# Norm-gain load split into an early and a late DMA, and the cross-attention head-output matmuls regrouped by PSUM bank

A Trainium2 kernel in raw Bass, reviewed for correctness before it was run.

## The reference

~~~python
import jax, jax.numpy as jnp
from jax import lax
import numpy as np
D_MODEL = 2048
BATCH = 1
SEQ = 256
DEPTH = 1
CHUNK = 64
N_MEM = 256
MIX_WIDTH = D_MODEL
W_A = MIX_WIDTH // 2
G_A = 8
GA_DIM = W_A // G_A
SGU_BLOCK = 128
W_B = MIX_WIDTH - W_A
H_B = 8
DH_B = W_B // H_B
Q_BLOCK = 128
X_HEADS = 4
X_DH = D_MODEL // X_HEADS
D_FF = 5632
EPS = 1e-6
kernel_name = "hybrid_sgu_stickbreak_macaron_block"
def rmsnorm(x, g):
    xf = x.astype(jnp.float32)
    y = xf * lax.rsqrt(jnp.mean(xf * xf, axis=-1, keepdims=True) + EPS)
    return (y * g.astype(jnp.float32)).astype(x.dtype)
def layernorm(x, g, b):
    xf = x.astype(jnp.float32)
    mu = jnp.mean(xf, axis=-1, keepdims=True)
    var = jnp.mean(jnp.square(xf - mu), axis=-1, keepdims=True)
    y = (xf - mu) * lax.rsqrt(var + EPS)
    return (y * g.astype(jnp.float32) + b.astype(jnp.float32)).astype(x.dtype)
def swiglu(x, w_in, w_out):
    gate, up = jnp.split(x @ w_in, 2, axis=-1)
    return (jax.nn.silu(gate) * up) @ w_out
def spatial_gating_unit(za, ln_g, ln_b, w_s, b_s):
    bsz, seq, _ = za.shape
    u, v = jnp.split(za, 2, axis=-1)
    v = layernorm(v.reshape(bsz, seq, G_A, GA_DIM),
                  ln_g.reshape(G_A, GA_DIM), ln_b.reshape(G_A, GA_DIM))
    v = v.reshape(bsz, seq // SGU_BLOCK, SGU_BLOCK, G_A, GA_DIM)
    cidx = jnp.arange(SGU_BLOCK) // CHUNK
    mask = cidx[None, :] <= cidx[:, None]
    w = jnp.where(mask[None], w_s, jnp.zeros((), w_s.dtype))
    mixed = jnp.einsum('gts,bnsgc->bntgc', w, v) + b_s.T[:, :, None]
    return u * mixed.reshape(bsz, seq, W_A)
def stick_breaking_attention(q, k, v):
    seq = q.shape[1]
    q = q * (DH_B ** -0.5)
    outs = []
    for i in range(seq // Q_BLOCK):
        end = (i + 1) * Q_BLOCK
        q_blk = q[:, i * Q_BLOCK:end]
        k_pre, v_pre = k[:, :end], v[:, :end]
        z = jnp.einsum('bqhd,bkhd->bhqk', q_blk, k_pre).astype(jnp.float32)
        t_pos = i * Q_BLOCK + jnp.arange(Q_BLOCK)
        s_pos = jnp.arange(end)
        causal = s_pos[None, :] < t_pos[:, None]
        log_beta = jax.nn.log_sigmoid(z)
        log_1m = jnp.where(causal, jax.nn.log_sigmoid(-z), 0.0)
        rest = lax.cumsum(log_1m, axis=3, reverse=True) - log_1m
        a = jnp.where(causal, jnp.exp(log_beta + rest), 0.0)
        outs.append(jnp.einsum('bhqk,bkhd->bqhd', a.astype(v.dtype), v_pre))
    return jnp.concatenate(outs, axis=1)
def memory_cross_attention(xn, memn, w_cq, w_ckv, w_co):
    bsz, seq, _ = xn.shape
    q = (xn @ w_cq).reshape(bsz, seq, X_HEADS, X_DH) * (X_DH ** -0.5)
    k, v = jnp.split(memn @ w_ckv, 2, axis=-1)
    k = k.reshape(bsz, N_MEM, X_HEADS, X_DH)
    v = v.reshape(bsz, N_MEM, X_HEADS, X_DH)
    s = jnp.einsum('bshd,bmhd->bhsm', q, k).astype(jnp.float32)
    p = jax.nn.softmax(s, axis=-1).astype(v.dtype)
    o = jnp.einsum('bhsm,bmhd->bshd', p, v).reshape(bsz, seq, D_MODEL)
    return o @ w_co
def setup_inputs(seed: int = 0) -> dict:
    key = jax.random.key(seed)
    ks = jax.random.split(key, 32)
    f32 = jnp.float32
    def w(k, shape, fan_in):
        return jax.random.normal(k, shape, f32) * (fan_in ** -0.5)
    def gain(k, shape):
        return 1.0 + 0.05 * jax.random.normal(k, shape, f32)
    L = DEPTH
    return {
        "x": jax.random.normal(ks[0], (BATCH, SEQ, D_MODEL), f32),
        "mem": jax.random.normal(ks[1], (BATCH, N_MEM, D_MODEL), f32),
        "ffn1_norm": gain(ks[2], (L, D_MODEL)),
        "ffn1_w_in": w(ks[3], (L, D_MODEL, 2 * D_FF), D_MODEL),
        "ffn1_w_out": w(ks[4], (L, D_FF, D_MODEL), D_FF),
        "mix_norm": gain(ks[5], (L, D_MODEL)),
        "w_mix_in": w(ks[6], (L, D_MODEL, 2 * W_A + 3 * W_B), D_MODEL),
        "ln_v_gain": gain(ks[7], (L, W_A)),
        "ln_v_bias": 0.02 * jax.random.normal(ks[8], (L, W_A), f32),
        "spatial_w": w(ks[9], (L, G_A, SGU_BLOCK, SGU_BLOCK), SGU_BLOCK),
        "spatial_b": 1.0 + 0.1 * jax.random.normal(ks[10], (L, G_A, SGU_BLOCK), f32),
        "gnorm_a": gain(ks[11], (L, W_A)),
        "gnorm_b": gain(ks[12], (L, W_B)),
        "w_mix_out": w(ks[13], (L, MIX_WIDTH, D_MODEL), MIX_WIDTH),
        "cross_norm": gain(ks[14], (L, D_MODEL)),
        "mem_norm": gain(ks[15], (L, D_MODEL)),
        "w_cq": w(ks[16], (L, D_MODEL, D_MODEL), D_MODEL),
        "w_ckv": w(ks[17], (L, D_MODEL, 2 * D_MODEL), D_MODEL),
        "w_co": w(ks[18], (L, D_MODEL, D_MODEL), D_MODEL),
        "ffn2_norm": gain(ks[19], (L, D_MODEL)),
        "ffn2_w_in": w(ks[20], (L, D_MODEL, 2 * D_FF), D_MODEL),
        "ffn2_w_out": w(ks[21], (L, D_FF, D_MODEL), D_FF),
        "final_norm": gain(ks[22], (D_MODEL,)),
    }
def reference(x, mem, ffn1_norm, ffn1_w_in, ffn1_w_out, mix_norm, w_mix_in,
              ln_v_gain, ln_v_bias, spatial_w, spatial_b, gnorm_a, gnorm_b,
              w_mix_out, cross_norm, mem_norm, w_cq, w_ckv, w_co,
              ffn2_norm, ffn2_w_in, ffn2_w_out, final_norm):
    bsz, seq, _ = x.shape
    h = x
    for l in range(DEPTH):
        h = h + 0.5 * swiglu(rmsnorm(h, ffn1_norm[l]), ffn1_w_in[l], ffn1_w_out[l])
        z = rmsnorm(h, mix_norm[l]) @ w_mix_in[l]
        za = jax.nn.gelu(z[..., :2 * W_A])
        q, k, v = jnp.split(z[..., 2 * W_A:], 3, axis=-1)
        y_a = spatial_gating_unit(za, ln_v_gain[l], ln_v_bias[l], spatial_w[l], spatial_b[l])
        y_b = stick_breaking_attention(q.reshape(bsz, seq, H_B, DH_B),
                                       k.reshape(bsz, seq, H_B, DH_B),
                                       v.reshape(bsz, seq, H_B, DH_B)).reshape(bsz, seq, W_B)
        y = jnp.concatenate([rmsnorm(y_a, gnorm_a[l]), rmsnorm(y_b, gnorm_b[l])], axis=-1)
        h = h + y @ w_mix_out[l]
        h = h + memory_cross_attention(rmsnorm(h, cross_norm[l]), rmsnorm(mem, mem_norm[l]),
                                       w_cq[l], w_ckv[l], w_co[l])
        h = h + 0.5 * swiglu(rmsnorm(h, ffn2_norm[l]), ffn2_w_in[l], ffn2_w_out[l])
    return rmsnorm(h, final_norm)
_drawn_inputs = setup_inputs
def setup_inputs(seed=0):
    import zlib
    import numpy as np
    out = dict(_drawn_inputs(seed))
    spreads = {}
    factors = {'ln_v_gain': 3.582,
     'ln_v_bias': 8.0,
     'cross_norm': 8.0,
     'mem_norm': 8.0,
     'ffn2_norm': 4.025}
    for name, (base, spread) in spreads.items():
        noise = np.random.default_rng([zlib.crc32(name.encode()), seed]).standard_normal(out[name].shape)
        drawn = base * np.exp(spread * noise) if base else spread * noise
        out[name] = __import__('jax').numpy.asarray(drawn.astype(out[name].dtype))
    for name, factor in factors.items():
        out[name] = (out[name] * factor).astype(out[name].dtype)
    return out
~~~

## The kernel before

This version passed the check below.

Parts that the change does not touch are left out, as marked.

~~~python
from contextlib import ExitStack
import concourse.bass as bass
from concourse import mybir
from concourse.alu_op_type import AluOpType as ALU
P = 128
D = 2048
TOK = 256
FF = 5632
W_GROUP = 1024
HEADS_B = 8
EPS = 1e-6
CH = 512
NT = TOK // P
UK = 2
RING = 4
DC = D // CH
KT = D // P
U8 = KT // UK
FKT = FF // P
U22 = FKT // UK
WARM = 8
FJ = FF // CH
OUT_SCALE = float(D) ** -0.5
FFN1_IN = 0
FFN1_OUT = FFN1_IN + 2 * FJ * U8
MIX_IN = FFN1_OUT + DC * U22
CKV = MIX_IN + 10 * U8
MIX_OUT = CKV + 2 * DC * U8
CQ = MIX_OUT + DC * U8
CO = CQ + DC * U8
FFN2_IN = CO + DC * U8
FFN2_OUT = FFN2_IN + 2 * FJ * U8
UNITS = FFN2_OUT + DC * U22
MIX_COLS = [1024, 1536, 0, 512, 2048, 3072, 2560, 3584, 4096, 4608]
CKV_COLS = [D + CH * c for c in range(DC)] + [CH * c for c in range(DC)]
FILLS = [("x", U8), ("hid1", FJ), ("h1", DC), ("ya0", 1), ("ya1", 1), ("yb0", 1), ("yb1", 1),
         ("h2", DC)] + [(f"cq{k}", 1) for k in range(DC)] + [("h3", DC), ("hid2", FJ)]
PE_FILLS = [("h2", 1)]
TURNS = [("hid1", FJ), ("h1", DC), ("qk", 4), ("ya0", 1), ("ya1", 1), ("ck0", 1), ("yb0", 1),
         ("ck1", 1), ("yb1", 1), ("ck2", 1), ("ck3", 1), ("h2", DC - 1)] + [(f"cq{k}", 1) for k in range(DC)] + [
         ("h3", DC), ("hid2", FJ)]
AUX = ["sgu0", "sgu1"]
for _j in range(4):
    AUX += [f"z{_j}", f"cum{_j}", f"av{_j}"]
AUX += ["s0", "pt0", "o0", "s1", "pt1", "o1", "s2", "pt2", "o2", "s3", "pt3", "o3"]
STATS = ["x", "h1", "ln0", "ln1", "mem", "ya", "yb", "h2", "h3", "out0", "out1"]
SQUARES = [("x", DC), ("h1", DC), ("mem", DC), ("ya", 2), ("yb", 2), ("h2", DC), ("h3", DC),
           ("out", DC - 1)]
GAIN_ROWS = [("ffn1_norm", 16), ("mix_norm", 16), ("gnorm_a", 8), ("gnorm_b", 8), ("cross_norm", 16),
             ("mem_norm", 16), ("ffn2_norm", 16), ("spatial_b", 8)]
GAIN_AT = {}
for _name, _rows in GAIN_ROWS:
    GAIN_AT[_name] = sum(r for _, r in GAIN_ROWS[:len(GAIN_AT)])
N_GAINS = sum(r for _, r in GAIN_ROWS)
STAGED = [("qk", 4), ("ck", DC), ("cq", DC)]
RESIDUAL = [("x", 1), ("h1", DC), ("h2", DC), ("h3", DC), ("out", DC)]
VALUES = [("bv", 2), ("cv", DC)]
def number(order, name, k=0):
    n = 0
    for other, count in order:
        if other == name:
            return n + k
        n += count
    raise KeyError(name)
def split_number(name, k=0):
    return number(FILLS, name, k)
Y_FILLS = ["ya0", "ya1", "yb0", "yb1"]
Y_AT = [(0, 4), (1, 4), (6, 4), (7, 4)]
MEM_AT = [(1, 6), (3, 2), (4, 2), (5, 0)]
H3_AT = [(2, 7), (3, 1), (4, 1)]
Y_GAINS = [GAIN_AT["gnorm_a"], GAIN_AT["gnorm_a"] + 4, GAIN_AT["gnorm_b"], GAIN_AT["gnorm_b"] + 4]
FIRST_PAIR = ([(side, u) for u in range(5) for side in range(2)] + [(0, u) for u in range(5, U8)]
              + [(1, u) for u in range(5, U8)])
X_AT = [FIRST_PAIR.index((0, u)) for u in range(U8)]
HALVED = 3
HEAD_PAIR = ([(0, u) for u in range(U8 - 2)] + [(1, u) for u in range(5)] + [(0, u) for u in range(U8 - 2, U8)]
             + [(1, u) for u in range(5, U8)])
HEAD_END = HEAD_PAIR.index((0, U8 - 1)) + 1
LAST_HALVED = 3
OUT_DVE = [slice(0, 256), slice(256, 2 * CH), slice(3 * CH, D)]
CO_PAIR = [(c, 2 * head + i) for heads in ((0, 1), (2,), (3,)) for c in range(2) for head in heads
# ... lines 82 to 93 left out
def encoder_block(nc, x, x_cols, mem, mem_cols, first_cols, ws_cols, ffn1_w_in, ffn1_w_out, w_mix_in,
# ... lines 95 to 98 left out
    ACT = mybir.ActivationFunctionType
    AX = mybir.AxisListType.X
    ctx = ExitStack()
    with ctx:
        def sb(name, shape, dt=f32, scope=ctx):
            return scope.enter_context(nc.sbuf_tensor(name, shape, dt))
        def sem(name):
            return ctx.enter_context(nc.semaphore(name))
        def stat(name):
            return STATS.index(name)
        arrived = sb("arrived", [P, N_GAINS + CH])
        gains, junk = arrived[:, 0:N_GAINS], arrived[:, N_GAINS:N_GAINS + CH]
        first_x = junk[:, 0:TOK]
        minus_half = sb("minus_half", [P, 8])
        sq = sb("sq", [P, stat("out0"), NT, DC])
# ... lines 114 to 146 left out
        with ExitStack() as region:
# ... lines 148 to 164 left out
            with ExitStack() as inner:
                q_hi = sb("q_hi", [P, 4, TOK], f32r, inner)
                q_lo = sb("q_lo", [P, 4, TOK], f32r, inner)
                prob = sb("prob", [P, NT, TOK], f32, inner)
                p_hi = sb("p_hi", [P, NT, TOK], f32r, inner)
                p_lo = sb("p_lo", [P, NT, TOK], f32r, inner)
                k_lo = sb("k_lo", [P, 4, TOK], f32r, inner)
                v_lo = sb("v_lo", [P, NT, CH], f32r, inner)
        mem_k = qk_t
        xs = memq[:].rearrange("p t n -> p (t n)").rearrange("p (b n) -> p b n", n=P)
        bounce = nc.dram_tensor("bounce", (sum(n for _, n in TURNS), TOK, CH), f32, kind="Internal").ap()
        mem_v = uv
        def k_hi(head):
            return a_hi[:, 4 * head:4 * head + 4]
        def v_hi(head):
            return a_lo[:, 4 * head:4 * head + 4].rearrange("p (m b) n -> p m (b n)", m=NT)
        final_gain = row_gain[:].rearrange("p a n -> p (a n)").rearrange("p (a n) -> p a n", a=1)
        acc = ctx.enter_context(nc.psum_tensor("acc", [P, 2 * NT, CH], f32))
        tp = ctx.enter_context(nc.psum_tensor("tp", [P, 4, TOK], f32))
        aux = ctx.enter_context(nc.psum_tensor("aux", [P, 2, CH], f32))
        aux4 = aux[:].rearrange("p a (b n) -> p (a b) n", b=2)
        w_loaded = [sem(f"w_loaded{r}") for r in range(RING)]
        w_hi_done = sem("w_hi_done")
# ... lines 188 to 192 left out
        turned = sem("turned")
        t_hi = sem("t_hi")
        t_read = sem("t_read")
        aux_full = sem("aux_full")
        aux_read = sem("aux_read")
        o_hi = sem("o_hi")
        x_in = [sem(f"x_in{q}") for q in range(DC)]
        first_x_hi = sem("first_x_hi")
        first_w_in = [sem(f"first_w_in{p}") for p in range(HALVED)]
        first_hi = sem("first_hi")
        first_lo = sem("first_lo")
        x_t_in = [sem(f"x_t_in{u}") for u in range(U8)]
        mem_t_in = [sem(f"mem_t_in{q}") for q in range(DC)]
        mem_hi = sem("mem_hi")
        mem_lo = sem("mem_lo")
        gains_in = sem("gains_in")
        ln_in = sem("ln_in")
        ws_in = sem("ws_in")
        mem_in = sem("mem_in")
        fin_in = sem("fin_in")
        ones_set = sem("ones_set")
        consts = sem("consts")
        silu_done = sem("silu_done")
        hid_done = sem("hid_done")
        staged = sem("staged")
        gelu_done = sem("gelu_done")
        val_done = sem("val_done")
        res_done = sem("res_done")
        sq_done = sem("sq_done")
        half_squared = sem("half_squared")
        stat_in = sem("stat_in")
        stat_out = sem("stat_out")
# ... lines 225 to 268 left out
        def _(eng):
            def load(w, index, first, u, after_long=False, wait=True):
# ... lines 271 to 276 left out
                eng.dma_start(raw[:, u % RING].rearrange("p k n -> p (k n)"),
                              w[bass.ds(index, 1)].rearrange("a p n -> p (a n)")
                              ).then_inc(w_loaded[u % RING], 16)
            def send(turn, src, ready, count):
                eng.wait_ge(ready, count)
                eng.dma_start(bounce[bass.ds(turn, 1)].rearrange("a (t p) n -> p (a t) n", p=P), src
                              ).then_inc(sent, 16)
            def fetch(turn, first=False):
# ... lines 285 to 307 left out
            def load_x_t(u):
                eng.dma_start(x_t[:, UK * u:UK * u + UK], x_cols[:, UK * u:UK * u + UK]
                              ).then_inc(x_t_in[u], 16)
            def load_x(q):
                eng.dma_start(h[:, :, q * CH:(q + 1) * CH],
                              x[0, :, q * CH:(q + 1) * CH].rearrange("(t p) n -> p t n", p=P)
                              ).then_inc(x_in[q], 16)
            def ffn_in(w, base, hid, late=None, last=None):
                if base == FFN1_IN:
                    for p in range(2 * U8):
                        if p and p in X_AT:
                            load_x_t(X_AT.index(p))
                        load(w, p, base, p, wait=p >= RING)
                        if 6 <= p < 6 + DC:
                            load_x(p - 6)
                else:
                    chunk(w, 0, base, late=late, last=last)
                    chunk(w, U8, base + U8, before=last)
                with eng.Fori(1, FJ) as j:
                    chunk(w, 2 * U8 * j, base + 2 * U8 * j)
                    chunk(w, 2 * U8 * j + U8, base + 2 * U8 * j + U8, first=base == FFN1_IN,
                          late=(number(TURNS, hid) - 1 + j, stage[:], hid_done, silus[base] + j))
            silus = {FFN1_IN: 0, FFN2_IN: FJ}
            def ffn_out(w, base, hid, in_base, name):
                for u in range(U22):
                    if u == U8:
                        send(number(TURNS, hid, FJ - 1), stage[:], hid_done, silus[in_base] + FJ)
                    if u == U8 + 2:
                        fetch(number(TURNS, hid, FJ - 1))
                    load(w, u, base, u)
                with eng.Fori(1, DC) as n:
# ... lines 339 to 478 left out
        def _(eng):
# ... lines 480 to 484 left out
            def split(base, n, u, length=U8, after_long=False, wait=True):
                loads = slot_loads(base, u % RING) + u // RING + rate(u, length) * n
                eng.wait_ge(w_loaded[u % RING], 16 * loads + 16)
                if wait:
                    eng.wait_ge(w_used, base + length * n + (u - ring_distance(u, after_long) + 1))
                eng.activation(w_hi[:, u % RING], raw[:, u % RING], ACT.Copy).then_inc(w_hi_done, 1)
            def fill_hi(ready, count, dst, gain=None):
                eng.wait_ge(ready, count)
                if gain is None:
                    eng.activation(dst, tp[:], ACT.Copy).then_inc(t_hi, 1)
                    return
                for i in range(4):
                    last = eng.activation(dst[:, i], tp[:, i], ACT.Copy,
                                          scale=gains[:, bass.ds(gain + i, 1)])
                last.then_inc(t_hi, 1)
            def x_hi(u):
                eng.wait_ge(x_t_in[u], 16)
                for k in range(UK * u, UK * u + UK):
                    last = eng.activation(a_hi[:, k], x_t[:, k], ACT.Copy,
                                          scale=gains[:, GAIN_AT["ffn1_norm"] + k:
                                                      GAIN_AT["ffn1_norm"] + k + 1])
                last.then_inc(t_hi, 1)
            def mem_part_hi(q):
                eng.wait_ge(mem_t_in[q], 16)
                for k in range(4 * q, 4 * q + 4):
                    last = eng.activation(b_hi[:, k], mem_t[:, k], ACT.Copy,
                                          scale=gains[:, GAIN_AT["mem_norm"] + k:
                                                      GAIN_AT["mem_norm"] + k + 1])
                last.then_inc(mem_hi, 1)
            def squares(name, n, src):
                if name != "x" or n > 0:
                    eng.wait_ge(sq_done, number(SQUARES, name) + n)
                for t in range(NT):
                    sums = out_sq[:, t, 1:] if name == "out" else sq[:, stat(name), t]
                    if t:
                        eng.wait_ge(half_squared, number(SQUARES, name) + n + 1)
                    eng.activation(junk[:], src[:, t], ACT.Square, scale=OUT_SCALE if name == "out" else 1.0,
                                   accum_out=sums[:, bass.ds(n, 1)]
                                   ).then_inc((half_squared, sq_done)[t], 1)
# ... lines 524 to 526 left out
            def to_stage(first, acc_at, rs, free, count):
                eng.wait_ge(w_used, first + U8)
                eng.wait_ge(free, count)
                for t in range(NT):
                    last = eng.activation(stage[:, t], acc[:, NT * acc_at + t], ACT.Copy,
                                          scale=rstd[:, stat(rs), t:t + 1])
                last.then_inc(staged, 1)
            def ffn_in(base, rs, first, hid, first_hi):
# ... lines 535 to 537 left out
                def silu(gate_used):
                    eng.wait_ge(stat_out, stat(rs) + 1)
                    eng.wait_ge(w_used, gate_used)
                    for t in range(NT):
                        last = eng.activation(stage[:, t], acc[:, t], ACT.Silu,
                                              scale=rstd[:, stat(rs), t:t + 1])
                    last.then_inc(silu_done, 1)
                def up(j, hid_dst=None):
# ... lines 546 to 559 left out
                    up(j, hid_hi[:, bass.ds(4 * j - 4 - KT, 4), :])
            def ffn_out(base, hid, name, h_hi, gain):
                for u in range(U22):
                    split(base, 0, u, U22)
                    if u == U8 + 1:
                        fill_hi(turned, number(TURNS, hid, FJ - 1) + 1, hid_hi[:, FKT - KT - 4:FKT - KT])
                with eng.Fori(1, DC) as n:
                    for u in range(U22):
                        split(base, n, u, U22, after_long=True)
                        if u == 4:
                            eng.wait_ge(res_done, number(RESIDUAL, name) + n)
                            squares(name, n - 1, stage[:])
                        if u == U8 + 1 and h_hi is not None:
                            fill_hi(turned, number(TURNS, name) + n,
                                    h_hi[:, bass.ds(4 * n - 4, 4), :], gain - 4 + 4 * n)
            eng.dma_start(arrived[:, 0:N_GAINS + TOK], first_cols[:]).then_inc(gains_in, 16)
            eng.dma_start(x_t[:, 1], x_cols[:, 1]).then_inc(x_t_in[0], 16)
            eng.wait_ge(ones_set, 1)
            eng.activation(nmax[:, 0:1], ones[:, 0:1], ACT.Copy).then_inc(act_self, 1)
            steps[0] += 1
            def first_pair_of_x(silu):
                for p in range(2 * U8):
                    if p == 0:
                        eng.wait_ge(first_w_in[0], 16)
                        eng.activation(w_hi[:, 0, 0], raw[:, 0, 0], ACT.Copy).then_inc(first_hi, 1)
                        eng.wait_ge(gains_in, 16)
                        eng.wait_ge(x_t_in[0], 16)
                        eng.activation(a_hi[:, 1], x_t[:, 1], ACT.Copy, scale=gains[:, 1:2]).then_inc(t_hi, 1)
                        eng.wait_ge(w_loaded[0], 16)
                        eng.activation(w_hi[:, 0, 1], raw[:, 0, 1], ACT.Copy).then_inc(w_hi_done, 1)
                        continue
                    if p in X_AT:
                        x_hi(X_AT.index(p))
                    if p < HALVED:
                        eng.wait_ge(first_w_in[p], 16)
                        eng.activation(w_hi[:, p, 0], raw[:, p, 0], ACT.Copy).then_inc(first_hi, 1)
                        eng.wait_ge(w_loaded[p], 16)
                        eng.activation(w_hi[:, p, 1], raw[:, p, 1], ACT.Copy).then_inc(w_hi_done, 1)
                        continue
                    split(FFN1_IN, p // U8, p % U8, wait=p >= RING)
                    if 10 <= p < 10 + DC:
                        q = p - 10
                        eng.wait_ge(x_in[q], 16)
                        squares("x", q, h[:, :, q * CH:(q + 1) * CH])
                silu(FFN1_IN + FIRST_PAIR.index((0, U8 - 1)) + 1)
            ffn_in(FFN1_IN, "x", first_pair_of_x, "hid1", b_hi)
            ffn_out(FFN1_OUT, "hid1", "h1", a_hi, GAIN_AT["mix_norm"])
            def gelu(c, done):
                eng.wait_ge(w_used, done)
                for t in range(NT):
                    last = eng.activation(uv[:, t, MIX_COLS[c]:MIX_COLS[c] + CH], acc[:, NT * (c % 2) + t],
                                          ACT.Gelu_apprx_tanh, scale=rstd[:, stat("h1"), t:t + 1])
                last.then_inc(gelu_done, 1)
            for c in range(10):
                first = MIX_IN + U8 * c
                for u in range(U8):
                    split(MIX_IN, c, u, after_long=c == 0)
                    if u == 0 and c == 2:
                        eng.wait_ge(stat_out, stat("h1") + 1)
                        gelu(0, MIX_IN + HEAD_END)
                    if u == 1 and 2 <= c <= 5:
                        mem_part_hi(c - 2)
                    if u == 0 and c == 4:
                        eng.wait_ge(ws_done, 1)
                        eng.activation(ws_hi[:], ws_t[:], ACT.Copy).then_inc(ws_hi_done, 1)
                    if u == 4 and 4 <= c <= 5:
                        half = c - 4
# ... lines 627 to 629 left out
                        at = W_GROUP + half * CH
                        eng.activation(gv_hi[:], uv[:, :, at:at + CH], ACT.Copy).then_inc(gv_hi_done, 1)
                    if u == 6 and 5 <= c <= 6:
                        eng.wait_ge(ya_done, c - 4)
# ... lines 634 to 646 left out
                    if u == 2 and c == 1:
                        fill_hi(turned, number(TURNS, "h1", 3) + 1, a_hi[:, 3 * 4:4 * 4],
                                GAIN_AT["mix_norm"] + 3 * 4)
            for c in range(2 * DC):
                first = CKV + U8 * c
                for u in range(U8):
# ... lines 653 to 655 left out
                    if u == 0 and c == 0:
                        eng.activation(tri_r[:], tri[:], ACT.Copy).then_inc(sums_ready, 1)
                        eng.activation(ones_r[:], ones[:], ACT.Copy).then_inc(sums_ready, 1)
                    if u == 1 and 1 <= c <= 4:
                        eng.wait_ge(ex_done, c)
                        eng.activation(ex[:], ex[:], ACT.Exp).then_inc(exp_done, 1)
                    if (c, u) in Y_AT:
                        q = Y_AT.index((c, u))
                        fill_hi(turned, number(TURNS, Y_FILLS[q]) + 1, a_hi[:, 4 * q:4 * q + 4], Y_GAINS[q])
                    if u == 2 and c == 3:
                        eng.wait_ge(yb_done, 2)
# ... lines 667 to 676 left out
                    if u == 6 and c < 4:
                        eng.wait_ge(sp_masked, c + 1)
                        eng.activation(sp_hi[:], sp[:], ACT.Copy).then_inc(sp_hi_done, 1)
                    if u == 5 and c == 4:
                        eng.wait_ge(yb_done, 4)
# ... lines 682 to 700 left out
            def keys_hi(head):
                eng.wait_ge(w_used, CQ)
                eng.wait_ge(turned, number(TURNS, f"ck{head}") + 1)
                eng.activation(k_hi(head), mem_k[:, 4 * head:4 * head + 4], ACT.Copy).then_inc(k_hi_done, 1)
            def values_hi(head):
                eng.wait_ge(w_used, CQ)
# ... lines 707 to 713 left out
            def prob_t_hi(head):
                eng.wait_ge(aux_full, AUX.index(f"pt{head}") + 1)
                eng.activation(p_hi[:], aux4[:, 2:4], ACT.Copy).then_inc(p_hi_done, 1)
            def head_out_hi(head):
                eng.wait_ge(aux_full, AUX.index(f"o{head}") + 1)
                eng.activation(a_hi[:, 4 * head:4 * head + 4], aux4, ACT.Copy).then_inc(o_hi, 1)
            for c in range(DC):
                for u in range(U8):
# ... lines 722 to 799 left out
            for n in range(DC):
# ... lines 801 to 803 left out
                eng.activation(h[:, 0, n * CH:(n + 1) * CH], src, ACT.Copy,
                               scale=rstd[:, stat("out0"), 0:1]).then_inc(out_act, 1)
            last_square(1, 2, slice(0, CH // 2))
            eng.wait_ge(out_rstd, 2)
# ... lines 808 to 811 left out
        def _(eng):
# ... lines 813 to 821 left out
            def fill_lo(split_fill, dst, hi, gain=None):
                eng.wait_ge(t_hi, split_fill + 1)
                if gain is None:
                    eng.tensor_tensor(dst, tp[:], hi.bitcast(f32), ALU.subtract).then_inc(t_read, 1)
# ... lines 826 to 831 left out
            def x_lo(u):
                eng.wait_ge(t_hi, split_number("x", u) + 1)
                for k in range(UK * u, UK * u + UK):
                    g = GAIN_AT["ffn1_norm"] + k
# ... lines 836 to 851 left out
            def turn_fill(name, n, k):
                eng.wait_ge(t_read, number(FILLS, name) + n)
                turn(k, tp[:])
            def residual(done, acc_at, n, scale=1.0):
                eng.wait_ge(w_used, done)
                cols = h[:, :, bass.ds(CH * n, CH)]
                eng.scalar_tensor_tensor(out=cols, in0=acc[:, bass.ds(NT * acc_at, NT), :], scalar=scale,
                                         in1=cols, op0=ALU.mult, op1=ALU.add).then_inc(res_done, 1)
            def mean_square(name, quarters, width):
                eng.wait_ge(sq_done, number(SQUARES, name, quarters - 1) + 1)
# ... lines 862 to 903 left out
            def ffn_out(base, hidden, hid, name, hi, lo, gain):
# ... lines 905 to 915 left out
                with eng.Fori(1, DC) as n:
                    for u in range(U22):
                        split(u, base + U22 * n + u)
                        if u == 3:
# ... lines 920 to 924 left out
                            eng.scalar_tensor_tensor(
                                out=stage[:], in0=acc[:, bass.ds(NT * ((n - 1) % 2), NT), :], scalar=0.5,
                                in1=h[:, :, bass.ds(CH * n - CH, CH)], op0=ALU.mult, op1=ALU.add
                                ).then_inc(res_done, 1)
                        if u == 5:
                            eng.wait_ge(res_done, number(RESIDUAL, name) + n)
                            cols = h[:, :, bass.ds(CH * n - CH, CH)]
                            if hi is not None:
                                eng.tensor_scalar(cols, stage[:], 1.0, None, ALU.mult)
                            for t in range(NT if hi is None else 0):
                                eng.tensor_tensor(cols[:, t:t + 1], stage[:, t:t + 1],
                                                  final_gain[:, :, bass.ds(CH * n - CH, CH)], ALU.mult)
                        if u == U8 and hi is not None:
                            turn_fill(name, n - 1, number(TURNS, name) - 1 + n)
                        if u == U8 + 1 and hi is not None:
                            fill_lo(split_number(name) - 1 + n, lo[:, bass.ds(4 * n - 4, 4), :],
                                    hi[:, bass.ds(4 * n - 4, 4), :], gain - 4 + 4 * n)
            eng.wait_ge(gains_in, 16)
            eng.sem_inc(res_done, 1)
            def first_pair_of_x():
                for p in range(2 * U8):
                    if p == 0:
                        eng.tensor_scalar(a_hi[:, 0], first_x, gains[:, 0:1], None, ALU.mult
                                          ).then_inc(first_x_hi, 1)
                        for k, src, ready in ((0, first_x, first_x_hi), (1, x_t[:, 1], t_hi)):
                            eng.wait_ge(ready, 1)
                            eng.scalar_tensor_tensor(
                                out=a_lo[:, k], in0=src, scalar=gains[:, k:k + 1],
                                in1=a_hi[:, k].bitcast(f32), op0=ALU.mult, op1=ALU.subtract
                                ).then_inc((first_lo, t_read)[k], 1)
                            eng.wait_ge((first_hi, w_hi_done)[k], 1)
                            eng.tensor_tensor(w_lo[:, 0, k], raw[:, 0, k], w_hi[:, 0, k].bitcast(f32),
                                              ALU.subtract).then_inc((first_lo, w_lo_done)[k], 1)
                        continue
                    if p in X_AT:
                        x_lo(X_AT.index(p))
                    if p < HALVED:
                        eng.wait_ge(first_hi, 1 + p)
                        eng.tensor_tensor(w_lo[:, p, 0], raw[:, p, 0], w_hi[:, p, 0].bitcast(f32),
                                          ALU.subtract).then_inc(first_lo, 1)
                        eng.wait_ge(w_hi_done, p + 1)
                        eng.tensor_tensor(w_lo[:, p, 1], raw[:, p, 1], w_hi[:, p, 1].bitcast(f32),
                                          ALU.subtract).then_inc(w_lo_done, 1)
                        continue
                    split(p, p)
                    if p == 10 + DC:
                        mean_square("x", DC, D)
            hidden = ffn_in(FFN1_IN, "x", first_pair_of_x, "hid1", b_hi, b_lo)
            ffn_out(FFN1_OUT, hidden, "hid1", "h1", a_hi, a_lo, GAIN_AT["mix_norm"])
            def normalise_v(half):
                v = uv[:, :, W_GROUP + half * CH:W_GROUP + (half + 1) * CH]
                k = stat(f"ln{half}")
                eng.wait_ge(gelu_done, half + 1)
                for t in range(NT):
                    for g in range(4):
                        last = eng.bn_stats(out=bn[:, 4 * t + g], in_=v[:, t, g * P:(g + 1) * P])
                chain(last)
                for i in range(8):
                    last = eng.bn_aggr(out=mv[:, i], in_=bn[:, i])
                chain(last)
                eng.tensor_scalar(tot[:, k, 0:8], mv[:, :, 1], 1.0, EPS, ALU.mult, ALU.add
                                  ).then_inc(stat_in, 1)
            def apply_v(half):
                v = uv[:, :, W_GROUP + half * CH:W_GROUP + (half + 1) * CH]
                k = stat(f"ln{half}")
                eng.wait_ge(stat_out, k + 1)
                for t in range(NT):
                    for g in range(4):
                        i = 4 * t + g
                        grp = v[:, t, g * P:(g + 1) * P]
                        last = eng.tensor_scalar(grp, grp, mv[:, i, 0:1], rstd[:, k, i:i + 1],
                                                 ALU.subtract, ALU.mult)
                last.then_inc(v_norm, 1)
            def gate_half(half):
                eng.wait_ge(aux_full, AUX.index(f"sgu{half}") + 1)
                eng.wait_ge(gelu_done, 3 + half)
                for g in range(4):
                    u = uv[:, :, (4 * half + g) * P:(4 * half + g + 1) * P]
                    m = aux4[:, g].rearrange("p (t c) -> p t c", t=NT)
                    at = GAIN_AT["spatial_b"] + 4 * half + g
                    last = eng.scalar_tensor_tensor(out=u, in0=m, scalar=gains[:, at:at + 1], in1=u,
                                                    op0=ALU.add, op1=ALU.mult)
                chain(last)
                eng.sem_inc(ya_done, 1)
                eng.sem_inc(aux_read, 1)
            for c in range(10):
                first = MIX_IN + U8 * c
                for u in range(U8):
# ... lines 1013 to 1027 left out
                    if u == 6 and c == 7:
                        eng.wait_ge(stat_out, stat("ya") + 1)
                        for t in range(NT):
                            y = uv[:, t, 0:W_GROUP]
                            last = eng.tensor_scalar(y, y, rstd[:, stat("ya"), t:t + 1], None, ALU.mult)
                        last.then_inc(ya_done, 1)
                    if u == 4 and c == 5:
# ... lines 1035 to 1143 left out
            def row_maxima(head):
                eng.wait_ge(aux_full, AUX.index(f"s{head}") + 1)
                chain(eng.tensor_reduce(out=nmax[:], in_=aux4[:, 0:NT], axis=AX, op=ALU.max))
                eng.tensor_scalar(nmax[:], nmax[:], -float(CH) ** -0.5, None, ALU.mult).then_inc(nmax_done, 1)
            def normalise(head):
                eng.wait_ge(prob_exp, head + 1)
# ... lines 1150 to 1165 left out
            def values_lo(head):
# ... lines 1167 to 1169 left out
                eng.tensor_tensor(v_lo[:], mem_v[:, :, CH * head:CH * head + CH],
                                  v_hi(head).bitcast(f32), ALU.subtract).then_inc(v_lo_done, 1)
            def head_out_lo(head):
                eng.wait_ge(o_hi, head + 1)
# ... lines 1174 to 1295 left out
        def _(eng):
# ... lines 1297 to 1401 left out
            def first_pair_of_x():
                by_part(0, [0], (first_x_hi, 1), (first_hi, 1), (first_lo, 1), (first_lo, 2))
                by_part(0, [1], (t_hi, 1), (w_hi_done, 1), (t_read, 1), (w_lo_done, 1)).then_inc(w_used, 1)
                for p in range(1, 2 * U8):
                    side, u = FIRST_PAIR[p]
# ... lines 1407 to 1453 left out
            for c in range(2 * DC):
# ... lines 1455 to 1459 left out
                for u in range(U8):
# ... lines 1461 to 1487 left out
                    if u == 7 and c < 4:
# ... lines 1489 to 1492 left out
                        for a in range(2):
                            head = slice((2 * c + a) * P, (2 * c + a + 1) * P)
                            eng.matmul(mixed[:, a, 0], ex[:, a, 0:P], vb[:, 0, head], start=True,
                                       stop=True)
# ... lines 1497 to 1501 left out
            for c in range(DC):
# ... lines 1503 to 1507 left out
                for u in range(U8):
                    if c == 0 and u % 2 == 0:
                        eng.wait_ge(t_read, number(FILLS, Y_FILLS[u // 2]) + 1)
                    unit_d(first, u, a_hi, a_lo, c % 2)
            def scores(head):
                eng.wait_ge(t_hi, split_number(f"cq{head}") + 1)
                eng.wait_ge(k_lo_done, head + 1)
                eng.wait_ge(aux_read, AUX.index(f"s{head}"))
                for t in range(NT):
                    rows = slice(t * P, (t + 1) * P)
                    for k in range(4):
                        eng.matmul(aux4[:, t], q_hi[:, k, rows], k_hi(head)[:, k], start=k == 0, stop=False)
                        eng.matmul(aux4[:, t], q_hi[:, k, rows], k_lo[:, k], start=False, stop=False)
                    if t == 0:
                        eng.wait_ge(t_read, number(FILLS, f"cq{head}") + 1)
                    for k in range(4):
                        last = eng.matmul(aux4[:, t], q_lo[:, k, rows], k_hi(head)[:, k], start=False,
                                          stop=k == 3)
                last.then_inc(aux_full, 1)
            def transpose_probs(head):
                eng.wait_ge(prob_done, head + 1)
                for m in range(NT):
                    for t in range(NT):
                        last = eng.transpose(aux4[:, 2 + m, t * P:(t + 1) * P],
                                             prob[:, t, m * P:(m + 1) * P], ident[:])
                last.then_inc(aux_full, 1)
            def head_out(head):
                eng.wait_ge(aux_read, AUX.index(f"pt{head}"))
                eng.wait_ge(p_hi_done, head + 1)
                eng.wait_ge(v_lo_done, head + 1)
                for k in range(4):
                    cols = slice(k * P, (k + 1) * P)
                    for m in range(NT):
                        eng.matmul(aux4[:, k], v_hi(head)[:, m, cols], p_hi[:, m], start=m == 0, stop=False)
                        eng.matmul(aux4[:, k], v_lo[:, m, cols], p_hi[:, m], start=False, stop=False)
                    if k == 0:
                        eng.wait_ge(aux_read, AUX.index(f"o{head}"))
                    for m in range(NT):
                        last = eng.matmul(aux4[:, k], v_hi(head)[:, m, cols], p_lo[:, m], start=False,
                                          stop=m == NT - 1)
                last.then_inc(aux_full, 1)
            for c in range(DC):
                first = CQ + U8 * c
                if c < 2:
                    eng.wait_ge(res_done, number(RESIDUAL, "h2", 2 + c) + 1)
                else:
                    eng.wait_ge(staged, number(STAGED, "cq", c - 2) + 1)
                for u in range(U8):
                    if c == 0 and u % 2 == 0:
                        eng.wait_ge(t_read, number(FILLS, "h2", u // 2) + 1)
                    unit_d(first, u, b_hi, b_lo, c % 2)
                    if u == 2 and c == 0:
                        fill_h("h2", "h2", DC - 1)
                    if u == 1 and c >= 2:
                        transpose_probs(c - 2)
# ... lines 1563 to 1567 left out
            for pos, (c, u) in enumerate(CO_PAIR):
# ... lines 1569 to 1572 left out
                products(CO + pos, pos % RING,
                         lambda i: (a_hi[:, UK * u + i], a_lo[:, UK * u + i]), c, u == 0, u == U8 - 1)
                if pos % U8 == 1:
                    transpose_probs(2 + pos // U8)
# ... lines 1577 to 1580 left out
            for c in range(2, DC):
                eng.wait_ge(res_done, number(RESIDUAL, "h3", c - 2) + 1)
                for u in range(U8):
                    unit_d(CO + U8 * c, u, a_hi, a_lo, c % 2)
            ffn_in(FFN2_IN, b_hi, b_lo, lambda: head_pair(FFN2_IN, b_hi, b_lo, "h3"))
            ffn_out(FFN2_OUT, FFN2_IN, a_hi, a_lo, "hid2", "out")
def k_tiles(a):
    return a.reshape(-1, P, a.shape[-1]).transpose(1, 0, 2)
def lay_out(inputs):
    import numpy as np
    turned = np.arange(CH).reshape(4, 4, 32).transpose(1, 0, 2).reshape(-1)
    rows_of = {"ffn1_w_out": FJ, "ffn2_w_out": FJ, "w_mix_in": DC, "w_cq": DC - 1,
               "ffn2_w_in": DC, "w_mix_out": DC,
               "mix_norm": DC, "cross_norm": DC - 1, "ffn2_norm": DC, "gnorm_a": 2, "gnorm_b": 2}
    cols_of = {"w_mix_in": MIX_COLS[4:8], "w_ckv": CKV_COLS[DC:], "w_cq": [CH * c for c in range(DC)]}
    def turned_rows(name, w):
# ... lines 1597 to 1631 left out
def kernel(**inputs):
# ... lines 1633 to 1638 left out
    for name, a in lay_out(inputs).items():
        arrays["in_" + name] = a
        args.append(nc.dram_tensor("in_" + name, a.shape, mybir.dt.from_np(a.dtype),
                                   kind="ExternalInput").ap())
    out = nc.dram_tensor("out_h", (1, TOK, D), mybir.dt.float32, kind="ExternalOutput").ap()
# ... lines 1644 to 1647 left out
~~~

## The change

The opening DMA now brings only the `ffn1_norm` gains and the first columns of x, so the first products can begin sooner. The other gains follow on the sync queue during the first pair of chunks, and ScalarE and VectorE wait for them before the first `ffn_out`. In `head_out`, the products that need only `p_hi` now run for two column blocks in different PSUM banks before the PE waits for `p_lo`. This gives the PE twice as much work to cover that wait, and no two open accumulation groups share a bank.

~~~diff
--- before.py
+++ after.py
@@ -45,14 +45,15 @@
 AUX += ["s0", "pt0", "o0", "s1", "pt1", "o1", "s2", "pt2", "o2", "s3", "pt3", "o3"]
 STATS = ["x", "h1", "ln0", "ln1", "mem", "ya", "yb", "h2", "h3", "out0", "out1"]
 SQUARES = [("x", DC), ("h1", DC), ("mem", DC), ("ya", 2), ("yb", 2), ("h2", DC), ("h3", DC),
            ("out", DC - 1)]
-GAIN_ROWS = [("ffn1_norm", 16), ("mix_norm", 16), ("gnorm_a", 8), ("gnorm_b", 8), ("cross_norm", 16),
-             ("mem_norm", 16), ("ffn2_norm", 16), ("spatial_b", 8)]
+GAIN_ROWS = [("mix_norm", 16), ("gnorm_a", 8), ("gnorm_b", 8), ("cross_norm", 16), ("mem_norm", 16),
+             ("ffn2_norm", 16), ("spatial_b", 8), ("ffn1_norm", 16)]
 GAIN_AT = {}
 for _name, _rows in GAIN_ROWS:
     GAIN_AT[_name] = sum(r for _, r in GAIN_ROWS[:len(GAIN_AT)])
 N_GAINS = sum(r for _, r in GAIN_ROWS)
+FIRST_GAIN = GAIN_AT["ffn1_norm"]
 STAGED = [("qk", 4), ("ck", DC), ("cq", DC)]
 RESIDUAL = [("x", 1), ("h1", DC), ("h2", DC), ("h3", DC), ("out", DC)]
 VALUES = [("bv", 2), ("cv", DC)]
 def number(order, name, k=0):
@@ -205,8 +206,9 @@
         mem_t_in = [sem(f"mem_t_in{q}") for q in range(DC)]
         mem_hi = sem("mem_hi")
         mem_lo = sem("mem_lo")
         gains_in = sem("gains_in")
+        other_gains_in = sem("other_gains_in")
         ln_in = sem("ln_in")
         ws_in = sem("ws_in")
         mem_in = sem("mem_in")
         fin_in = sem("fin_in")
@@ -319,8 +321,11 @@
                             load_x_t(X_AT.index(p))
                         load(w, p, base, p, wait=p >= RING)
                         if 6 <= p < 6 + DC:
                             load_x(p - 6)
+                        if p == 10:
+                            eng.dma_start(arrived[:, 0:FIRST_GAIN], first_cols[:, 0:FIRST_GAIN]
+                                          ).then_inc(other_gains_in, 16)
                 else:
                     chunk(w, 0, base, late=late, last=last)
                     chunk(w, U8, base + U8, before=last)
                 with eng.Fori(1, FJ) as j:
@@ -571,9 +576,10 @@
                             squares(name, n - 1, stage[:])
                         if u == U8 + 1 and h_hi is not None:
                             fill_hi(turned, number(TURNS, name) + n,
                                     h_hi[:, bass.ds(4 * n - 4, 4), :], gain - 4 + 4 * n)
-            eng.dma_start(arrived[:, 0:N_GAINS + TOK], first_cols[:]).then_inc(gains_in, 16)
+            eng.dma_start(arrived[:, FIRST_GAIN:N_GAINS + TOK], first_cols[:, FIRST_GAIN:]
+                          ).then_inc(gains_in, 16)
             eng.dma_start(x_t[:, 1], x_cols[:, 1]).then_inc(x_t_in[0], 16)
             eng.wait_ge(ones_set, 1)
             eng.activation(nmax[:, 0:1], ones[:, 0:1], ACT.Copy).then_inc(act_self, 1)
             steps[0] += 1
@@ -583,9 +589,10 @@
                         eng.wait_ge(first_w_in[0], 16)
                         eng.activation(w_hi[:, 0, 0], raw[:, 0, 0], ACT.Copy).then_inc(first_hi, 1)
                         eng.wait_ge(gains_in, 16)
                         eng.wait_ge(x_t_in[0], 16)
-                        eng.activation(a_hi[:, 1], x_t[:, 1], ACT.Copy, scale=gains[:, 1:2]).then_inc(t_hi, 1)
+                        eng.activation(a_hi[:, 1], x_t[:, 1], ACT.Copy,
+                                       scale=gains[:, FIRST_GAIN + 1:FIRST_GAIN + 2]).then_inc(t_hi, 1)
                         eng.wait_ge(w_loaded[0], 16)
                         eng.activation(w_hi[:, 0, 1], raw[:, 0, 1], ACT.Copy).then_inc(w_hi_done, 1)
                         continue
                     if p in X_AT:
@@ -602,8 +609,9 @@
                         eng.wait_ge(x_in[q], 16)
                         squares("x", q, h[:, :, q * CH:(q + 1) * CH])
                 silu(FFN1_IN + FIRST_PAIR.index((0, U8 - 1)) + 1)
             ffn_in(FFN1_IN, "x", first_pair_of_x, "hid1", b_hi)
+            eng.wait_ge(other_gains_in, 16)
             ffn_out(FFN1_OUT, "hid1", "h1", a_hi, GAIN_AT["mix_norm"])
             def gelu(c, done):
                 eng.wait_ge(w_used, done)
                 for t in range(NT):
@@ -943,14 +951,14 @@
             eng.sem_inc(res_done, 1)
             def first_pair_of_x():
                 for p in range(2 * U8):
                     if p == 0:
-                        eng.tensor_scalar(a_hi[:, 0], first_x, gains[:, 0:1], None, ALU.mult
+                        eng.tensor_scalar(a_hi[:, 0], first_x, gains[:, FIRST_GAIN:FIRST_GAIN + 1], None, ALU.mult
                                           ).then_inc(first_x_hi, 1)
                         for k, src, ready in ((0, first_x, first_x_hi), (1, x_t[:, 1], t_hi)):
                             eng.wait_ge(ready, 1)
                             eng.scalar_tensor_tensor(
-                                out=a_lo[:, k], in0=src, scalar=gains[:, k:k + 1],
+                                out=a_lo[:, k], in0=src, scalar=gains[:, FIRST_GAIN + k:FIRST_GAIN + k + 1],
                                 in1=a_hi[:, k].bitcast(f32), op0=ALU.mult, op1=ALU.subtract
                                 ).then_inc((first_lo, t_read)[k], 1)
                             eng.wait_ge((first_hi, w_hi_done)[k], 1)
                             eng.tensor_tensor(w_lo[:, 0, k], raw[:, 0, k], w_hi[:, 0, k].bitcast(f32),
@@ -969,8 +977,9 @@
                     split(p, p)
                     if p == 10 + DC:
                         mean_square("x", DC, D)
             hidden = ffn_in(FFN1_IN, "x", first_pair_of_x, "hid1", b_hi, b_lo)
+            eng.wait_ge(other_gains_in, 16)
             ffn_out(FFN1_OUT, hidden, "hid1", "h1", a_hi, a_lo, GAIN_AT["mix_norm"])
             def normalise_v(half):
                 v = uv[:, :, W_GROUP + half * CH:W_GROUP + (half + 1) * CH]
                 k = stat(f"ln{half}")
@@ -1534,18 +1543,21 @@
             def head_out(head):
                 eng.wait_ge(aux_read, AUX.index(f"pt{head}"))
                 eng.wait_ge(p_hi_done, head + 1)
                 eng.wait_ge(v_lo_done, head + 1)
-                for k in range(4):
-                    cols = slice(k * P, (k + 1) * P)
-                    for m in range(NT):
-                        eng.matmul(aux4[:, k], v_hi(head)[:, m, cols], p_hi[:, m], start=m == 0, stop=False)
-                        eng.matmul(aux4[:, k], v_lo[:, m, cols], p_hi[:, m], start=False, stop=False)
-                    if k == 0:
+                for pair in ((0, 2), (1, 3)):
+                    for k in pair:
+                        cols = slice(k * P, (k + 1) * P)
+                        for m in range(NT):
+                            eng.matmul(aux4[:, k], v_hi(head)[:, m, cols], p_hi[:, m], start=m == 0, stop=False)
+                            eng.matmul(aux4[:, k], v_lo[:, m, cols], p_hi[:, m], start=False, stop=False)
+                    if pair[0] == 0:
                         eng.wait_ge(aux_read, AUX.index(f"o{head}"))
-                    for m in range(NT):
-                        last = eng.matmul(aux4[:, k], v_hi(head)[:, m, cols], p_lo[:, m], start=False,
-                                          stop=m == NT - 1)
+                    for k in pair:
+                        cols = slice(k * P, (k + 1) * P)
+                        for m in range(NT):
+                            last = eng.matmul(aux4[:, k], v_hi(head)[:, m, cols], p_lo[:, m], start=False,
+                                              stop=m == NT - 1)
                 last.then_inc(aux_full, 1)
             for c in range(DC):
                 first = CQ + U8 * c
                 if c < 2:
~~~

## The check

The check is the build for the chip, then a run in the instruction-level simulator with its race detector on. The run must end, and the outputs must be finite and agree with the reference within bounds. The ways it can end:

A. it passes
B. a data race: two accesses to the same memory (SBUF, PSUM or DRAM) that nothing orders, a PSUM bank conflict among them
C. a semaphore race: a wait that different increments can meet, or an increment or clear that is not ordered with a wait and can change what the wait sees
D. deadlock or hang: instructions wait on each other for ever, whether the build finds the cycle, the simulator stops, or the run times out
E. NaN or inf turns up in an output or on the way
F. wrong values: finite, but they differ from the reference by more than the check allows
G. a read of memory that was never written or still holds another tile's data, or an access out of bounds
H. the build refuses the kernel: no space, an operand or instruction that the hardware rules do not allow, or a check of the builder such as low-precision accumulation
I. the chip stops the program with an error

## The review, before the run

**Gain layout.** The rows sum to 16+8+8+16+16+16+8+16 = 104, so `FIRST_GAIN` is 88. The first DMA covers columns 88 to 359 on both sides (104 + 256 = 360). The late DMA covers 0 to 87. Together they fill the same bytes as before without overlap. The host side should follow `GAIN_ROWS`, but the packing code is not shown.

**Users of the early gains.** The literal indices `gains[:, 0:1]`, `gains[:, 1:2]` and `gains[:, k:k + 1]` are all rebased on `FIRST_GAIN`. `x_hi` and `x_lo` already use `GAIN_AT["ffn1_norm"]`. These reads stay behind `gains_in`.

**Users of the late gains.** The shown users are the fills with `mix_norm`, `mem_part_hi`, the Y fills and `gate_half`. All of them follow `eng.wait_ge(other_gains_in, 16)` on their own engine. One DMA gives 16, and both waits ask for 16. The DMA is issued at `p == 10` and depends on nothing behind either wait, so there is no cycle.

**Zero base.** `GAIN_AT["mix_norm"]` is now 0. `fill_hi` and `fill_lo` test `gain is None`, so 0 is not mistaken for absent. `gain - 4 + 4 * n` starts at 0 for n = 1, and offsets of the form `4 * n - 4` are already in use.

**Junk region.** `first_x` and `junk` keep their columns, and the late DMA does not touch them.

**PSUM banks in `head_out`.** `aux` is `[P, 2, CH]` f32, which is two banks. `aux4[:, 0]` and `[:, 1]` share the first; `[:, 2]` and `[:, 3]` share the second. The Trainium skill's page "PSUM — Partial Sum Buffer" says that a starting matmul clears the written bits of its whole bank over the quadrants it writes. Pair (0, 2) opens one group per bank, and both close before (1, 3) starts. The accumulation is sound and each group keeps its order of terms.

**What the second bank still holds.** This place deserves the least trust. `transpose_probs` writes the transposed probabilities to `aux4[:, 2 + m, ...]`, so `pt{head}` fills the whole second bank. It has two consumers. ScalarE copies `aux4[:, 2:4]` to `p_hi` and raises `p_hi_done`. The low part `p_lo` must then be formed from the same PSUM data; that VectorE code is not shown, but it should be what counts `pt{head}` in `aux_read`.

The waits in front of the products are these:
- `aux_read >= AUX.index(f"pt{head}")` says only that `s{head}` has been read, which frees the first bank. For head 0 the index is 15 (2 + 12 entries precede `s0` at 14).
- `p_hi_done` says that ScalarE has finished with the second bank.
- `v_lo_done` concerns `v_lo`.

The wait that says `pt{head}` has been read is `aux_read >= AUX.index(f"o{head}")`, which is 16 for head 0. The old loop passed it at `k == 0`, before anything wrote `aux4[:, 2]`. It protected both `p_lo` and the second bank. The new loop issues four matmuls into `aux4[:, 2]`, the first with `start=True`, before that wait. The PE may overwrite the probabilities while VectorE is still reading them for `p_lo`.

**Could something else order it?** Either VectorE forms `p_lo` before `v_lo`, or it forms `p_lo` before a weight split that the PE has already awaited. The first would make the old mid-loop wait idle. For the second, take head 3. Its transposes follow `pos` 9 and its output is needed from `pos` 12, so `head_out(3)` comes at about `pos` 10 or 11. With `RING = 4`, VectorE can be at split 13 by the end of unit 9. Placing `p_lo` before split 11 would leave it only about one unit ahead. An accidental ordering is unlikely for all four heads.

The consequence is an unordered PE write and VectorE read of one bank. Depending on timing, `p_lo` would also be wrong, but a race detector should report the pair first.

Chances: A 12, B 79, C 1, D 2, E 1, F 3, G 1, H 1, I 0.

Forecast: B

## The result

The version failed with a data race.

~~~text
PsumBankConflict: PSUM bank conflict (core 0): PE WRITE(aux) and the earlier DVE READ(aux) both use PSUM bank 7, partitions 0-31, and nothing orders them: the earlier instruction is DVE instruction #757 and engine PE is only synchronized with DVE instructions through #753. Two engines may not access one 2048-byte PSUM bank within the same 32-partition quadrant at the same time, reads included and whether or not their bytes overlap (here partitions 0-127 on DVE and 0-127 on PE): the bank is one single-ported RAM per partition and the hardware does not arbitrate. On trn2 the NEFF runs to completion and NRT reports TRAINIUM_NC_ERROR_TYPE_PSUM_COLLISION (NRT_EXEC_COMPLETED_WITH_ERR, code 1004), a colliding read can return corrupted data and a colliding Activation or DVE write is mostly dropped; measured for every pairing of a PE write, an Activation read or write and a DVE read or write in one block, clean across quadrants and across banks. Order the two with a semaphore wait, or put them on different banks. (neuron-cc's scheduler fences such pairs, in a pass concourse does not run; Tile serializes the accesses to each PSUM bank.)
Prior Instruction I-5629 : DVE TensorTensor wait:S[p_hi_done]>=1 out=[dt.float32r@p_lo_set:[[512, 128], [1, 512]]] in=[dt.float32@aux_set+512:[[1024, 128], [1, 512]], dt.float32@p_hi_set:[[512, 128], [1, 512]]] op=AluOpType.subtract  update:S[aux_read]++1
Current Instruction I-10211 :  PE Matmult out=[dt.float32@aux_set+512:[[1024, 128], [1, 256]]] in=[dt.float32r@p_hi_set:[[512, 128], [1, 256]], dt.float32r@a_lo_set+256:[[4096, 128], [1, 128]]] start_tensor_calc=True stop_tensor_calc=False tile_size=(128, 128) tile_position=(0, 0) 
~~~

## The repair

A later version passed the same check. Against the failing version:

~~~diff
--- before.py
+++ after.py
@@ -1538,31 +1538,28 @@
                 for m in range(NT):
                     for t in range(NT):
                         last = eng.transpose(aux4[:, 2 + m, t * P:(t + 1) * P],
                                              prob[:, t, m * P:(m + 1) * P], ident[:])
                 last.then_inc(aux_full, 1)
             def head_out(head):
                 eng.wait_ge(aux_read, AUX.index(f"pt{head}"))
                 eng.wait_ge(p_hi_done, head + 1)
                 eng.wait_ge(v_lo_done, head + 1)
-                for pair in ((0, 2), (1, 3)):
-                    for k in pair:
-                        cols = slice(k * P, (k + 1) * P)
-                        for m in range(NT):
-                            eng.matmul(aux4[:, k], v_hi(head)[:, m, cols], p_hi[:, m], start=m == 0, stop=False)
-                            eng.matmul(aux4[:, k], v_lo[:, m, cols], p_hi[:, m], start=False, stop=False)
-                    if pair[0] == 0:
+                for k in range(4):
+                    cols = slice(k * P, (k + 1) * P)
+                    for m in range(NT):
+                        eng.matmul(aux4[:, k], v_hi(head)[:, m, cols], p_hi[:, m], start=m == 0, stop=False)
+                        eng.matmul(aux4[:, k], v_lo[:, m, cols], p_hi[:, m], start=False, stop=False)
+                    if k == 0:
                         eng.wait_ge(aux_read, AUX.index(f"o{head}"))
-                    for k in pair:
-                        cols = slice(k * P, (k + 1) * P)
-                        for m in range(NT):
-                            last = eng.matmul(aux4[:, k], v_hi(head)[:, m, cols], p_lo[:, m], start=False,
-                                              stop=m == NT - 1)
+                    for m in range(NT):
+                        last = eng.matmul(aux4[:, k], v_hi(head)[:, m, cols], p_lo[:, m], start=False,
+                                          stop=m == NT - 1)
                 last.then_inc(aux_full, 1)
             for c in range(DC):
                 first = CQ + U8 * c
                 if c < 2:
                     eng.wait_ge(res_done, number(RESIDUAL, "h2", 2 + c) + 1)
                 else:
                     eng.wait_ge(staged, number(STAGED, "cq", c - 2) + 1)
                 for u in range(U8):
                     if c == 0 and u % 2 == 0:
~~~

## Why

**The fault.** The change makes `head_out` write the second bank of `aux` before the wait that says VectorE has finished reading that bank.

`aux` is `[P, 2, CH]` in f32, which is two banks. `acc` takes four banks and `tp` two, and the message's bank 7 agrees with `aux4[:, 2]` and `aux4[:, 3]` lying in the second bank of `aux`. `transpose_probs` fills that whole bank through `aux4[:, 2 + m, t * P:(t + 1) * P]`.

Two engines then read the bank. ScalarE copies `aux4[:, 2:4]` into `p_hi`. VectorE subtracts `p_hi` from the same PSUM data to form `p_lo`. The tool prints that second reader: a subtract with output `p_lo_set`, input `aux_set+512`, a wait on `p_hi_done` of 1, and the update `S[aux_read]++1`.

**The counts.** In `AUX`, two `sgu` entries and twelve `z`, `cum` and `av` entries come first, so `s0` is 14, `pt0` is 15 and `o0` is 16. The first wait, `eng.wait_ge(aux_read, AUX.index(f"pt{head}"))`, asks for 15 at head 0. That covers the entries up to `s0` and frees only the first bank. The read of `pt0` is the sixteenth increment, and only `eng.wait_ge(aux_read, AUX.index(f"o{head}"))` asks for it. The waits on `p_hi_done` and `v_lo_done` do not reach the subtract.

**The order of events.** For the pair (0, 2), the new loop issues four matmuls into `aux4[:, 0]`, which is safe. It then issues the first matmul into `aux4[:, 2]`, and the wait for `o0` still lies ahead.

The printed Matmult is that instruction. Its output starts at 512 in `aux_set`. Its stationary operand starts at 256 in `a_lo_set`, which is `v_hi(0)` with m = 0 and k = 2. It reads `p_hi` from its start and has the start flag set. The PE is ordered after VectorE only through #753, and the subtract is #757, so the tool reports the pair.

The conflict is more than a shared bank. The matmul's columns 512 to 767 lie inside the 512 columns that the subtract reads, so the probabilities could be overwritten before use.

**The repair.** It restores the loop over `k`. Before the wait, `k == 0` writes only `aux4[:, 0]` in the first bank. The wait for `o{head}` then precedes every write that `head_out` makes to `aux4[:, 2]` and `aux4[:, 3]`. The increment it waits for sits on the subtract itself, so the wait orders the write after the read. This is a cure and does not merely silence the detector. The price is the extra work that the pairs placed ahead of the wait.

The gain changes have nothing to do with the fault. The reordered `GAIN_ROWS`, `FIRST_GAIN`, the second DMA and both waits on `other_gains_in` stay in the version that passed.

Another form might keep eight products ahead of the wait: use blocks 0 and 1, both in the free bank, with `start` set only on the first matmul of block 0 and `stop` only on the last matmul of block 1, so that block 1 finds its written bits clear. This was not run. Pairing 0 and 1 with both starts kept would be wrong, because the second start clears the bits of the first open group.

**Not settled.** The run stopped at head 0. The same code serves the other heads, but no run shows whether each of them is also unordered. Nor does any run show whether the values would have come out wrong.

## On a chip

Yes, where the two accesses overlap in time. The Trainium skill's page "PSUM — Partial Sum Buffer" says that a PE write meeting a VectorE read in one bank and quadrant raises `PSUM_COLLISION` (status 1004) and that colliding reads mostly return wrong data; the tool message gives the same status and says that a colliding read can return corrupted data. Even without a collision in the same cycle, the code lets a matmul overwrite probabilities that the subtract still has to read; how often the two would overlap on a chip is not shown.

## The review in hindsight

The review named the fault, the bank and the letter. The deciding step was to ask what the second bank still holds, and then to turn the two `aux_read` waits into counts: 15 for `pt0` frees only the scores' bank, and 16 for `o0` is the wait that frees the probabilities' bank. It also closed the easier question first, that one open group per bank keeps the accumulation sound, without taking that as proof that the bank was free.

Its one loose stretch is the argument about accidental ordering. It works through head 3, with "comes at about `pos` 10 or 11", and concludes only that an ordering is unlikely for all four heads. The report came from head 0, which it did not work through. The question had to be asked, because any other wait that put the subtract before the write would have removed the race; the VectorE code is not printed, and the tool's #753 and #757 settled it for head 0. The printed code does show that the old wait at `k == 0` preceded `head_out`'s first write to `aux4[:, 2]`, and that the new one follows it.

## What to carry to other kernels

When products are moved ahead of a wait, list everything that wait protected: the operand it is named for, and also any PSUM bank it frees. For each write that now comes earlier, find the last reader of that bank on every engine and the increment that reader raises, and compare its number with the waits still in front. Giving each open accumulation group a bank of its own keeps one group's start from clearing another's written bits, but it does not show that the bank is free.
